# A change to a kernel

A Trainium2 kernel in raw Bass. Each change is traced through the code before it is run; then its result is given, and at the end why.

## The inputs

From the reference program:

~~~python
D_MODEL = 1024
BATCH = 1
SEQ = 256
DEPTH = 2
PLE_DIM = 256
N_MIXERS = 2
D_FF = 2816
FFN_HALF = 0.5
MLA_HEADS = 16
MLA_Q_RANK = 512
MLA_KV_RANK = 256
MLA_NOPE = 64
MLA_ROPE = 32
MLA_V = 64
ROPE_THETA = 10000.0
FOX_HEADS = 16
FOX_HEAD_DIM = 64
Q_BLOCK = 128
EPS = 1e-6
N_MLA_LAYERS = (DEPTH + N_MIXERS - 1) // N_MIXERS
N_FOX_LAYERS = DEPTH // N_MIXERS
DEPTH_2 = 1
BRANCH_W = D_MODEL // 2
POOL_WINDOWS = (2, 4, 8, 16)
N_POOL_GROUPS = len(POOL_WINDOWS)
POOL_GROUP_W = BRANCH_W // N_POOL_GROUPS
DILATED_GROUPS = ((128, 1), (512, 4), (2048, 16))
N_ATT_GROUPS = len(DILATED_GROUPS)
HEAD_DIM = 64
HEADS_PER_GROUP = BRANCH_W // HEAD_DIM
N_ATT_HEADS = N_ATT_GROUPS * HEADS_PER_GROUP
QKV_W = N_ATT_HEADS * HEAD_DIM
NUM_BUCKETS = 32
MAX_DISTANCE = 1024
IN_W = 2 * BRANCH_W + 3 * QKV_W + BRANCH_W + 2 * D_MODEL
RMS_EPS = 1e-6
NEG_INF = -1e30
_drawn_inputs = setup_inputs
def setup_inputs(seed=0):
    out = dict(first_inputs(seed))
    for name, value in second_inputs(seed + 1).items():
        if name != "x":
            out[name + "_2"] = value
    return out
def setup_inputs(seed=0):
    import zlib
    import numpy as np
    out = dict(_drawn_inputs(seed))
    spreads = {}
    factors = {'mla_g_q_lat': 3.292,
     'mla_g_qn': 3.404,
     'mla_g_kn': 3.43,
     'fox_g_qn': 3.068,
     'fox_g_kn': 2.706,
     'norm_gain_2': 3.971,
     'b_gate_2': 28.701,
     'rel_bias_2': 4.641,
     'pool_scale_2': 3.137}
    for name, (base, spread) in spreads.items():
        noise = np.random.default_rng([zlib.crc32(name.encode()), seed]).standard_normal(out[name].shape)
        drawn = base * np.exp(spread * noise) if base else spread * noise
        out[name] = __import__('jax').numpy.asarray(drawn.astype(out[name].dtype))
    for name, factor in factors.items():
        out[name] = (out[name] * factor).astype(out[name].dtype)
    return out
~~~

## The kernel

This version passes the check below. Parts that the changes do not touch are left out, as marked.

~~~python
from contextlib import ExitStack
import numpy as np
import concourse.bass as bass
from concourse import mybir
F32 = mybir.dt.float32
F32R = mybir.dt.float32r
BF16 = mybir.dt.bfloat16
I32 = mybir.dt.int32
ALU = mybir.AluOpType
ACT = mybir.ActivationFunctionType
AX = mybir.AxisListType.X
P = 128
S = 256
NT = S // P
D = 1024
DK = D // P
FF = 2816
FCH = FF // 256
PLE = 256
H = 16
QR, KVR, ROPE, NOPE = 512, 256, 32, 64
DQ = NOPE + ROPE
LAT = QR + KVR + ROPE
HD = 64
G3, H8 = 3, 8
NH2 = G3 * H8
EPS = 1e-6
RING = 4
# ... lines 29 to 40 left out
RES, RUN = 4, 64
UNITS = [(0, n) for n in range(4)] + [(1, n) for n in range(2)] + [(2, n) for n in range(2)]
NU = len(UNITS)
U_FILLS = (2 * NU, 2 * NU, 2 * NU, NU)
U_FIRST = 6
WIN_IN = [16 * sum(8 if UNITS[j][0] == 0 else 4 for j in range(i % 2, i + 1, 2)) for i in range(NU)]
B2_COMBINE = U_FIRST + 2 * NU + 2
NRUN = 7 + 2
TAB = NRUN * 128
# ... lines 50 to 58 stand in the diff
        "b2": (40, 26, tuple([n + 2 * (b == 3) for b, n in enumerate(U_FILLS)]),
               tuple([n + 2 * (b == 3) for b, n in enumerate(U_FILLS)])),
    }
    order = [("n0", "norm"), ("f0", "ffn_t"), ("n1", "norm"), ("mla", "mla"), ("n2", "norm"),
             ("f1", "ffn_p"), ("n3", "norm"), ("p0", "ple"), ("n4", "norm"), ("f2", "ffn"), ("n5", "norm"),
             ("fox", "fox"), ("n6", "norm"), ("f3", "ffn_p"), ("n7", "norm"), ("p1", "ple"), ("n8", "norm"),
# ... lines 65 to 67 left out
    at = {}
    for name, kind in order:
        at[name] = (g, q, tuple(f), tuple(r))
        dg, dq, df, dr = sizes[kind]
        g, q = g + dg, q + dq
        f = [a + b for a, b in zip(f, df)]
# ... lines 74 to 79 stand in the diff
HEADS = heads_at()
TABLE_AT = (2, 4, 6)
S_FILL = 10
OT_READS = tuple(HEADS["mla"][1][b] + H for b in range(4))
OT_FILLS = tuple(HEADS["mla"][0][b] + (H // 2, H // 2, H, H)[b] for b in range(4))
SHARE_FILLS = (2, 2, 1, 1)
# ... lines 86 to 98 left out
def build(nc, I, out):
    with ExitStack() as ctx:
        def sem(name):
            return ctx.enter_context(nc.semaphore(name))
        top = [0]
        def sb(name, shape, dt=F32):
            n = int(np.prod(shape[1:])) * (2 if dt == BF16 else 4)
            t = nc.alloc_sbuf_tensor_at(name, list(shape), dt, offset=BASE + top[0])
# ... lines 107 to 128 left out
        rstd = sb("rstd", [P, NT])
# ... lines 130 to 143 left out
        def region():
            at = [0]
            def x(name, shape, dt=F32, offset=None):
                n = int(np.prod(shape[1:])) * (2 if dt == BF16 else 4)
                o = at[0] if offset is None else offset
                at[0] = max(at[0], o + (n + 31) // 32 * 32)
                return nc.alloc_sbuf_tensor_at(name, list(shape), dt, offset=XB + o)
            return x
# ... lines 152 to 159 stand in the diff
        x = region()
        gate = x("gate", [P, NT, D])
        x = region()
        qn = x("qn", [P, NT, H * DQ])
        kn = x("kn", [P, NT, H * DQ])
        vn = x("vn", [P, NT, H * HD])
# ... lines 166 to 168 left out
        ll = x("ll", [P, 6, S], F32R)
        qkT = x("qkT", [P, 2, 2 * S], offset=o_l)
        probs = x("probs", [P, 2, 3 * P], offset=o_l + 4 * 1024)
        pT = x("pT", [P, 2, 3 * P], offset=o_l + 7 * 1024)
        sqb = x("sqb", [P, 2, H * DQ], offset=o_l + 12 * 1024)
        rt = x("rt", [P, 4, H, 16])
# ... lines 175 to 185 stand in the diff
        posi = x("posi", [P, NT], I32)
        posf = x("posf", [P, NT])
        ang = x("ang", [P, NT, 16])
        turns = x("turns", [P, NT, 16])
        rc = x("rc", [P, 2, NT, 16])
        wrap = x("wrap", [P, NT, 16])
# ... lines 192 to 203 left out
        sqf = x("sqf", [P, 2, NT, 512], offset=8 * 1024 * 5 + 16 * 1024 - 8 * 1024 + 11 * 1024)
# ... lines 205 to 213 left out
        bands = x("bands", [P, 2, 4, S], offset=o_g)
        u = x("u", [P, NT, 512], offset=o_g + 8 * 1024)
        plT = x("plT", [P, 4, S], offset=o_g + 12 * 1024)
        wp = x("wp", [P, 4, P], offset=o_g + 16 * 1024)
# ... lines 218 to 222 left out
        yah = x("yah", [P, 4, S], F32R, offset=o_t)
        yal = x("yal", [P, 4, S], F32R, offset=o_t + 4 * S * 4)
        bg = x("bg", [P, 4, 512], offset=o_t + 8 * 1024)
# ... lines 226 to 236 left out
        oraw = sb("oraw", [P, G3, H8 // 2, S])
# ... lines 238 to 244 left out
        acc_t = ctx.enter_context(nc.psum_tensor("acc", [P, NT, 2, 512], F32))
        M = ctx.enter_context(nc.psum_tensor("misc", [P, 4, 512], F32))
        scratch = nc.dram_tensor("bias_by_offset", (H8, NRUN, RUN, 128), F32, kind="Internal")
        compact = nc.dram_tensor("bias_table", (H8, TAB), F32, kind="Internal")
        decay_d = nc.dram_tensor("decay_rows", (NT, H, P), F32, kind="Internal")
        h_d = nc.dram_tensor("h_by_token", (S, D), F32, kind="Internal")
        def acc(q, t):
            return acc_t[:, t, q % 2, :]
# ... lines 253 to 268 left out
        acc_read = [sem(f"acc_read{i}") for i in range(2)]
        m_ready = [sem(f"m_ready{i}") for i in range(4)]
        m_read = [sem(f"m_read{i}") for i in range(4)]
        proj_ready = sem("proj_ready")
        h_added = sem("h_added")
        sq_done = sem("sq_done")
# ... lines 275 to 281 stand in the diff
        lh_done = sem("lh_done")
        kv_ready = sem("kv_ready")
        h_half = sem("h_half")
        out_half = sem("out_half")
        sq_half = sem("sq_half")
# ... lines 287 to 304 left out
        table_out = sem("table_out")
# ... lines 306 to 324 left out
        def acc_reads(q):
            return 2 * (q // 2) + 2
# ... lines 327 to 341 left out
        def copy_kv(eng, fill, t, n):
            src = acc(fill, t).rearrange("p (h d) -> p h d", d=NOPE + HD)
# ... lines 344 to 352 left out
        def _(sp):
# ... lines 354 to 358 left out
            def fetch(g, parts, i=0):
                room(g, i)
                for dst, src in parts:
                    sp.dma_start(dst, src).then_inc(raw_in[g % RING], 16)
            def tall(g, w, row, col, n=512):
                dst = raw[:, g % RING, 0:4 * n].rearrange("p (k n) -> p k n", k=4)
                src = w[row:row + 512, col:col + n].rearrange("(k p) n -> p k n", p=P)
                fetch(g, [(dst[:, 2 * j:2 * j + 2, :], src[:, 2 * j:2 * j + 2, :]) for j in range(2)])
            def wide(g, w, row, col=0):
                dst = raw[:, g % RING, :].rearrange("p (k n) -> p k n", k=2)
                src = w[row:row + 256, col:col + D].rearrange("(k p) n -> p k n", p=P)
                fetch(g, [(dst[:, j:j + 1, :], src[:, j:j + 1, :]) for j in range(2)])
            def gate_up(g, w, k, c, i=0):
                dst = raw[:, g % RING, :].rearrange("p (k u n) -> p k u n", k=4, u=2)
                fetch(g, [(dst[:, :, j, :], w[512 * k:512 * k + 512, bass.ds(c * 256 + j * FF, 256)]
                           .rearrange("(k p) n -> p k n", p=P)) for j in range(2)], i)
            def ffn(name, w_in, w_out):
                g0 = PLAN[name][0]
                peel = 3 if g0 == 0 else 1
# ... lines 378 to 418 left out
            for n, c in enumerate(FOX_CHUNKS):
                for k in range(2):
                    tall(g + fox_group(n) + k, I["fox_w_in"][0], 512 * k, 512 * c)
                if n == 0:
                    dst = raw[:, (g + 2) % RING, 0:DK * H].rearrange("p (k n) -> p k n", k=DK)
                    src = I["fox_w_in"][0][:, 3 * D:3 * D + H].rearrange("(k p) n -> p k n", p=P)
# ... lines 425 to 442 left out
        def rows_ready(eng, r, t):
# ... lines 444 to 447 left out
            else:
# ... lines 449 to 451 left out
                eng.wait_ge(acc_read[q % 2], acc_reads(q) - 1 + t)
# ... lines 453 to 466 left out
        FIRST_SILU = {"f0": 0, "f1": 1, "f2": 2, "f3": 3}
# ... lines 468 to 471 left out
        def _(pe):
# ... lines 473 to 478 left out
            def open_acc(q, i=0):
                if q >= 2:
                    pe.wait_ge(acc_read[q % 2], acc_reads(q - 2) + 2 * i)
            def open_tile(q, t):
                if q >= 2:
                    pe.wait_ge(acc_read[q % 2], acc_reads(q - 2) - 1 + t)
# ... lines 485 to 491 left out
            def tall_group(g, q, ah_, al_, k0, kts, n, first, last, x_wait=None):
# ... lines 493 to 505 left out
            def wide_tile(g, q, t, ah_, al_, k0, first, last, between=None, x_wait=None):
# ... lines 507 to 537 left out
            def wide_stage(g0, q, ah_, al_, kts, k_first=0, x_wait=None, between=None, tiled=False,
# ... lines 539 to 542 left out
                last = kts // 2 - 1
                for t in range(NT):
# ... lines 545 to 547 left out
                    for j in range(last + 1):
                        if t == 0 and j != by_half:
                            wait_group(g0 + j)
                        wide_tile(g0 + j, q, t, ah_, al_, k_first + 2 * j, j == 0, j == last,
                                  between if t and j == last else None, x_wait)
            def turn(b, cols, src, rows=P, m=ident):
                return pe.transpose(M[0:rows, b, cols], src, m[:, :])
# ... lines 555 to 571 left out
            def turn_half(name, t, n):
                b = 2 * t + n
                open_m(b, PLAN[name][3][b])
                for k in range(4 * n, 4 * n + 4):
                    o = (k % 4) * P
                    mm = turn(b, slice(o, o + P), h[:, t, k * P:(k + 1) * P])
# ... lines 578 to 604 left out
                            mm.then_inc(w_used, 1)
            def ffn(name, nname, r, after, r_after, with_p=None):
                g0, q0, f0, r0 = PLAN[name]
                def chunk(c, i=0):
                    q, g = q0 + c, g0 + 2 * c
                    open_acc(q, i)
# ... lines 611 to 628 stand in the diff
                    chunk(c)
                with pe.Fori(0, (FCH - peel) // 2) as i:
                    for c in range(2):
                        chunk(peel + c, i)
# ... lines 633 to 639 stand in the diff
                        for t in range(NT):
# ... lines 641 to 647 stand in the diff
                            for t in range(NT):
                                for k in range(2):
                                    mm = turn(2, slice(k * S + t * P, k * S + (t + 1) * P),
                                              p_n[:, t, k * P:(k + 1) * P])
                            mm.then_inc(m_ready[2], 1)
                    if g0 == 0 and c in TABLE_AT:
                        j = TABLE_AT.index(c)
                        pe.wait_ge(const_ready, 1)
                        open_m(3, r0[3] + j)
                        for n in range(2 if j == 2 else 1):
                            h0, c0, w = ((0, 0, 448), (0, 448, 448), (H8 * (1 + n), 896 + 128 * n, 128))[j]
                            mm = pe.matmul(M[0:H8, 3, 128 * n:128 * n + w], rb[:, h0:h0 + H8], onehot[:, c0:c0 + w],
                                           start=True, stop=True)
                        mm.then_inc(m_ready[3], 1)
            def heads(ready):
                base = HEADS["mla"][1]
                sq = PLAN["mla"][1] + S_FILL
                def turned(i):
                    ready(i)
                    tb, tn = i % 2, i // 2
                    open_m(tb, base[tb] + 2 * tn)
                    for t in range(NT):
                        turn(tb, slice(t * P, (t + 1) * P), qn[:, t, i * DQ:(i + 1) * DQ], DQ)
                    for t in range(NT):
                        mm = turn(tb, slice(S + t * P, S + (t + 1) * P), kn[:, t, i * DQ:(i + 1) * DQ], DQ)
                    mm.then_inc(m_ready[tb], 1)
                def scores(j):
                    tb, tn = j % 2, j // 2
                    pe.wait_ge(m_read[tb], base[tb] + 2 * tn + 2)
# ... lines 677 to 685 left out
                def probabilities(j):
                    pe.wait_ge(acc_read[(sq + j) % 2], acc_reads(sq + j))
                    open_m(2, base[2] + j)
# ... lines 689 to 691 left out
                def values(j):
                    pe.wait_ge(m_read[2], base[2] + j + 1)
# ... lines 694 to 766 left out
            def turn_latents(ks, fill):
                pe.wait_ge(acc_read[fill % 2], acc_reads(fill))
# ... lines 769 to 810 left out
            def mla_ready(i):
                if i % 8 == 0:
# ... lines 813 to 815 left out
                    pe.wait_ge(acc_read[fill % 2], acc_reads(fill))
# ... lines 817 to 874 left out
            def even(i):
                if i < PAIRS:
                    fill = q + fox_fill(1 if i < PAIRS // 2 else 4)
                    if i % (PAIRS // 2) == 0:
                        pe.wait_ge(acc_read[fill % 2], acc_reads(fill))
# ... lines 880 to 885 left out
                if 0 <= j < PAIRS:
                    fill = q + fox_fill(2 if j < PAIRS // 2 else 5)
                    if j % (PAIRS // 2) == 0:
                        pe.wait_ge(acc_read[fill % 2], acc_reads(fill))
# ... lines 890 to 943 left out
            for n in range(1, 6):
                fill = q + fox_fill(n)
                open_acc(fill)
                for k in range(2):
                    w = fox_group(n) + k
                    wait_group(g + w)
                    for half in range(2):
# ... lines 951 to 961 left out
                        if (w, half) == (3, 0):
                            pe.wait_ge(acc_read[(q + 1) % 2], acc_reads(q + 1))
# ... lines 964 to 1010 left out
            def even(i):
                if i < NU:
                    grp, n = UNITS[i]
                    for c in B2_QKV[grp][0:2]:
                        fill = q + B2_FILL[c]
                        pe.wait_ge(acc_read[fill % 2], acc_reads(fill))
# ... lines 1017 to 1032 left out
            def odd(i):
# ... lines 1034 to 1046 left out
                if i:
# ... lines 1048 to 1052 left out
                    pe.wait_ge(acc_read[fill % 2], acc_reads(fill))
# ... lines 1054 to 1089 left out
            for c in range(len(B2_CHUNKS)):
# ... lines 1091 to 1096 left out
                for k in range(2):
# ... lines 1098 to 1102 left out
                    if w == 1:
# ... lines 1104 to 1106 left out
                        for n in range(NT):
                            dst = M[0:1, 3, n * P:(n + 1) * P].rearrange("p (a t j) -> p a t j", a=2, t=NT)
# ... lines 1109 to 1128 left out
                if c == 11:
                    fill = q + B2_MIX
                    open_acc(fill)
                    pe.wait_ge(acc_read[(q + B2_POOL) % 2], acc_reads(q + B2_POOL))
# ... lines 1133 to 1137 left out
                if c == 12:
                    pe.wait_ge(acc_read[(q + B2_MIX) % 2], acc_reads(q + B2_MIX))
# ... lines 1140 to 1143 left out
                if c == 14:
                    turn_shares(2)
                    fill = q + B2_FILL[11]
                    pe.wait_ge(acc_read[fill % 2], acc_reads(fill))
# ... lines 1148 to 1161 left out
            pe.wait_ge(acc_read[(q + B2_YAT) % 2], acc_reads(q + B2_YAT))
# ... lines 1163 to 1188 left out
        def _(act):
            act.dma_start(ident[:, :], I["c_mats"][0]).then_inc(ident_in, 16)
            act.dma_start(gains[:, :], I["gains"]).then_inc(gains_in, 16)
            done = [2]
            def raw_at(g):
                return 32 * (g // RING + (g % RING >= 2))
            def piece(k):
                w = slice(512 * (k % 4), 512 * (k % 4) + 512)
                act.wait_ge(piece_in[k], 16)
                act.activation(wh[:, k // 4, w], raw[:, k // 4, w], ACT.Copy).then_inc(piece_hi, 1)
            def split(g, i=0):
                s, n = g % RING, columns(g)
                act.wait_ge(raw_in[s], raw_at(g) + 32 * i)
                if g >= RING:
                    act.wait_ge(w_used, g - RING + 1 + RING * i)
                act.activation(wh[:, s, 0:n], raw[:, s, 0:n], ACT.Copy).then_inc(hi_done, 1)
# ... lines 1205 to 1213 left out
            def split_to(n):
                for g in range(done[0], min(n, NGROUPS)):
                    split(g)
                done[0] = max(done[0], min(n, NGROUPS))
            def split_halves():
# ... lines 1219 to 1222 left out
                for n in range(2):
                    w = slice(n * GC // 2, (n + 1) * GC // 2)
                    act.activation(wh[:, s, w], raw[:, s, w], ACT.Copy).then_inc((hi_half, hi_done)[n], 1)
# ... lines 1226 to 1230 left out
            def round_x(name, r, t, k):
# ... lines 1232 to 1238 left out
                act.activation(x_cols(xh, r, k, t), turned(r, k, t), ACT.Copy,
                               scale=gains[:, c:c + 1]).then_inc(xh_done, 1)
            def norm(name, r, before=None, gate=False):
                for t in range(NT):
# ... lines 1243 to 1250 left out
                    if r == 1 and t:
                        split_halves()
                        squares(r, 0)
                        split_to(done[0] + 1)
                        squares(r, 1)
                        continue
                    if r != 1 and t == (0 if r else NT - 1):
                        split_to(done[0] + 1)
                    for n in (t,) if r > 1 else range(NT) if t and not r else ():
                        squares(r, n)
            def scaled(r, t):
                act.wait_ge(rstd_done, NT * r + t + 1)
                return rstd[:, t:t + 1]
            def ffn(name, r):
                g0, q0, f0, _ = PLAN[name]
                def silus(c, i=0):
                    q, g = q0 + c, g0 + 2 * c + 1
                    for t in range(NT):
                        tile_ready(act, q, t, g, i, 2)
                        if c == 0:
# ... lines 1271 to 1300 stand in the diff
                       .then_inc(ph_done, 1)
                split_to(g0 + 3 * FCH + 2)
            act.wait_ge(gains_in, 16)
            act.activation(rs[:, 0, 0:1], gains[:, 0:1], ACT.Copy)
            norm("n0", 0, lambda t: piece(DK - 1))
            ffn("f0", 0)
            norm("n1", 1)
            act.wait_ge(m_read[3], PLAN["n1"][3][3])
            act.dma_start(compact[:, :], tsb[:, :]).then_inc(table_out, 16)
            g, q, f, r = PLAN["mla"]
            split_to(g + 4)
            for t in range(NT):
# ... lines 1313 to 1315 left out
                act.activation(kpr[:, t, :], acc(q, t)[:, KVR:KVR + ROPE], ACT.Square, scale=rstd[:, t:t + 1],
                               accum_out=kss[:, t:t + 1]).then_inc(lat_sq, 1)
            def round_latents(ks):
                for k in ks:
                    act.wait_ge(m_ready[k // 2], f[k // 2] + 1)
                    c = G_QLAT + k
                    act.activation(lh[:, k, :], M[:, k // 2, (k % 2) * S:(k % 2 + 1) * S], ACT.Copy,
# ... lines 1323 to 1326 left out
            for t in range(NT):
                tile_ready(act, q + 1, t, g + 3)
                act.activation(lat[:, t, 0:QR], acc(q + 1, t), ACT.Square, scale=rstd[:, t:t + 1],
# ... lines 1330 to 1337 left out
            def square_keys(c):
                act.wait_ge(table_out, 16)
                for t in range(NT):
                    for n in range(2):
                        fill = q + MLA_KV_FILL[c] + n
                        act.wait_ge(acc_read[fill % 2], acc_reads(fill))
                    act.activation(sqb[:, t, 1024 * c:1024 * c + 512].rearrange("p (h d) -> p h d", d=NOPE),
                                   kn4[:, t, 8 * c:8 * c + 8, 0:NOPE], ACT.Square).then_inc(heads_sq, 1)
            def square_queries(c, t):
                w = slice(768 * c, 768 * c + 768)
                q = PLAN["mla"][1]
                for n in (2 * c, 2 * c + 1):
                    fill = q + MLA_Q_FILL[n]
                    act.wait_ge(acc_read[fill % 2], acc_reads(fill))
# ... lines 1352 to 1416 left out
            def round_rows(fills):
                for b in range(4):
                    act.wait_ge(m_ready[b], fills[b] + 1)
                    t = b // 2
                    act.activation(xh[:, b % 2::2, t * P:(t + 1) * P], M[:, b, :].rearrange("p (k n) -> p k n", k=4),
                                   ACT.Copy).then_inc(oh_done, 1)
# ... lines 1423 to 1458 left out
            def even(i):
                if i < PAIRS:
                    act.wait_ge(m_ready[0], hf[0] + 2 * i + 1)
                    act.activation(qTf[:, :], M[:, 0, 0:S], ACT.Copy, scale=headg[:, 2:3]).then_inc(m_read[0], 1)
                if 0 <= i - 2 < PAIRS:
                    j = i - 2
                    act.wait_ge(m_ready[3], hf[3] + 2 * j + 2)
                    act.activation(of(j), M[:, 3, 0:S], ACT.Copy).then_inc(m_read[3], 1)
            def odd(i):
                if 0 <= i - 2 < PAIRS:
                    j = i - 2
                    act.wait_ge(m_read[2], hr[2] + 2 * j + 2)
                    act.activation(oh[:, j, :], of(j), ACT.Copy).then_inc(oh_done, 1)
                j = i - 1
                if 0 <= j < PAIRS:
                    act.wait_ge(m_ready[3], hf[3] + 2 * j + 1)
                    act.activation(pTf[:, 1, :], M[:, 3, 0:3 * P], ACT.Copy).then_inc(m_read[3], 1)
# ... lines 1476 to 1487 left out
            for n, c in enumerate(FOX_CHUNKS):
# ... lines 1489 to 1500 left out
                for t in range(NT):
# ... lines 1502 to 1510 left out
                    else:
                        act.activation(vf[:, t, 512 * (c - 4):512 * (c - 3)], acc(fill, t), ACT.Copy,
                                       scale=rstd[:, t:t + 1]).then_inc(acc_read[fill % 2], 1)
                    if n == 0:
                        if t == 0:
                            act.wait_ge(acc_read[q % 2], acc_reads(q - 2))
                        act.activation(qf[:, t, 0:512], acc(q, t), ACT.Copy).then_inc(acc_read[q % 2], 1)
# ... lines 1518 to 1527 left out
            def even(i):
                if i < NU:
                    n = 256 if UNITS[i][0] == 0 else 512
                    act.wait_ge(m_ready[0], hf[0] + 2 * i + 1)
                    act.activation(qT2[:, 0:n], M[:, 0, 0:n], ACT.Copy, scale=HD ** -0.5).then_inc(m_read[0], 1)
                if i:
                    act.wait_ge(m_ready[3], hf[3] + i)
                    act.activation(pT2[:, 1, :], M[:, 3, :], ACT.Copy).then_inc(m_read[3], 1)
# ... lines 1536 to 1556 left out
            for c, (what, j) in enumerate(B2_CHUNKS):
                fill = q + B2_FILL[c]
                for k in range(2):
# ... lines 1560 to 1574 left out
                    if w == B2_COMBINE + 6:
                        pf = q + B2_YBT
                        for b in range(2):
                            act.wait_ge(acc_read[pf % 2], acc_reads(pf) - 1 + b)
                            act.activation(ybh[:, 2 * b:2 * b + 2, :], yt[:, 2 * b:2 * b + 2, :], ACT.Copy)\
                               .then_inc(oh_done, 1)
                    if k == 1:
                        for t in range(NT):
                            if what in ("q", "v"):
                                tile_ready(act, fill, t, g + w)
                                act.activation(qkv[:, j % 2, 0 if what == "q" else 2, t, :], acc(fill, t),
                                               ACT.Copy, scale=scaledp(t)).then_inc(acc_read[fill % 2], 1)
# ... lines 1587 to 1590 left out
                            elif what == "g":
                                act.wait_ge(acc_read[fill % 2], acc_reads(fill) - 1 + t)
# ... lines 1593 to 1610 left out
            for b in range(4):
# ... lines 1612 to 1615 left out
                act.activation(zh[:, b % 2::2, t * P:(t + 1) * P], M[:, b, :].rearrange("p (k n) -> p k n", k=4),
                               ACT.Copy).then_inc(oh_done, 1)
            squares(9, 0)
            for n in range(2):
                fill, cols = q + B2_OUT + n, slice(512 * n, 512 * n + 512)
                act.wait_ge(acc_read[fill % 2], acc_reads(fill))
# ... lines 1622 to 1624 left out
            act.activation(hn[:, 1, 0:512], hn[:, 1, 0:512], ACT.Copy, scale=scaled(9, 1)).then_inc(y_done, 1)
# ... lines 1626 to 1628 left out
        def _(dve):
            done = [2]
# ... lines 1631 to 1640 left out
            def split(g, i=0):
                s, n = g % RING, columns(g)
                dve.wait_ge(hi_done, g - 1 + RING * i)
                dve.tensor_tensor(wl[:, s, 0:n], raw[:, s, 0:n], wh[:, s, 0:n].bitcast(F32), ALU.subtract)\
                   .then_inc(lo_done, 1)
# ... lines 1646 to 1661 left out
            def split_to(n):
                for g in range(done[0], min(n, NGROUPS)):
                    split(g)
                done[0] = max(done[0], min(n, NGROUPS))
# ... lines 1666 to 1675 left out
            def rest_x(name, r, t, k, n):
                dve.wait_ge(xh_done, NT * DK * r + n + 1)
                c = NORM_GAIN[r] + k
                dve.scalar_tensor_tensor(x_cols(xl, r, k, t), turned(r, k, t), gains[:, c:c + 1],
                                         x_cols(xh, r, k, t).bitcast(F32),
                                         ALU.mult, ALU.subtract).then_inc(m_read[place(r, k, t)[0]], 1)
# ... lines 1682 to 1689 left out
            def pair(ap):
                return ap.rearrange("p (k n) -> p k n", k=2)
# ... lines 1692 to 1728 left out
            def rope_tables():
                dve.wait_ge(sines, 1)
                for n in range(2):
                    for t in range(NT):
                        for c, (half, fn) in enumerate(((0, 0), (1, 1), (0, 1), (1, 0))):
# ... lines 1734 to 1742 left out
            def next_norm(name, r, q, g, scale, more=1):
# ... lines 1744 to 1754 left out
                for t in range(NT):
                    residual(q, g, scale, t)
                    if t and more == 2:
                        dve.wait_ge(hi_done, done[0] - 1)
                        split_halves()
                        split_to(done[0] + 1)
                    rest(name, r, t)
                if more == 1:
                    split_to(done[0] + more)
# ... lines 1764 to 1810 stand in the diff
            dve.wait_ge(gains_in, 16)
            rest("n0", 0, 0)
            piece(DK - 1)
            rest("n0", 0, 1)
            ffn("f0", 0, "n1")
            g, q, f, r = PLAN["mla"]
            split_to(g + 4)
            for t in range(NT):
                dve.wait_ge(lat_sq, 2 * t + 2)
                dve.tensor_scalar(kpe[:, t, :], acc(q, t)[:, KVR:KVR + ROPE], scaled(1, t), None, ALU.mult)
                dve.tensor_scalar(lat[:, t, QR:QR + KVR], acc(q, t)[:, 0:KVR], rstd[:, t:t + 1], None,
                                  ALU.mult).then_inc(acc_read[q % 2], 1)
            def rest_latents(ks):
                for k in ks:
# ... lines 1825 to 1827 left out
                    e = dve.scalar_tensor_tensor(ll[:, k, :], M[:, k // 2, (k % 2) * S:(k % 2 + 1) * S],
                                                 gains[:, c:c + 1], lh[:, k, :].bitcast(F32),
                                                 ALU.mult, ALU.subtract)
                    if k % 2:
                        e.then_inc(m_read[k // 2], 1)
            def rotate(eng, x1, x2, table, tmp, ln):
                for n, (x, c) in enumerate(((x1, 0), (x2, 1), (x1, 2), (x2, 3))):
                    ln(eng.tensor_tensor(tmp[n], x, table[c], ALU.mult))
# ... lines 1836 to 1841 stand in the diff
                dve.wait_ge(lat_sq, 2 * NT + t + 1)
                dve.tensor_scalar(lat[:, t, 0:QR], acc(q + 1, t), rstd[:, t:t + 1], None, ALU.mult)\
                   .then_inc(acc_read[(q + 1) % 2], 1)
            split_to(g + 7)
            heads3 = lambda ap, d: ap.rearrange("p (h d) -> p h d", d=d)
# ... lines 1847 to 1884 left out
            dve.wait_ge(acc_read[q % 2], acc_reads(q))
# ... lines 1886 to 1899 left out
            def heads():
# ... lines 1901 to 1919 left out
                def copy_turned(j):
# ... lines 1921 to 1924 left out
                    dve.wait_ge(acc_read[(sq + j) % 2], acc_reads(sq + j))
# ... lines 1926 to 1966 left out
            def rest_rows(done, banks):
                for b in banks:
                    t = b // 2
                    dve.wait_ge(oh_done, done + b + 1)
# ... lines 1971 to 1998 left out
            def ple(name, nname, r, after):
                g, q, _, _ = PLAN[name]
                def embed(t, n, between=None):
# ... lines 2002 to 2008 left out
                    dve.wait_ge(acc_read[(q + n) % 2], acc_reads(q + n))
# ... lines 2010 to 2014 left out
                    dve.wait_ge(acc_read[fill % 2], acc_reads(fill) - 1 + t)
# ... lines 2016 to 2047 left out
            def scale_heads(m):
                n = m + m // 2
                fill = q + fox_fill(n)
                if n == 0:
                    dve.wait_ge(acc_read[fill % 2], acc_reads(fill))
# ... lines 2053 to 2077 left out
            def odd(i):
# ... lines 2079 to 2105 left out
                if 0 <= i - 2 < PAIRS:
                    j = i - 2
                    dve.wait_ge(oh_done, OH["fox"] + j + 1)
                    dve.tensor_tensor(ol[:, j, :], of(j), oh[:, j, :].bitcast(F32), ALU.subtract).then_inc(ol_done, 1)
# ... lines 2110 to 2124 left out
            for n in range(1, 6):
                m = n - n // 3
                for k in range(2):
# ... lines 2128 to 2130 left out
                    if w == 3:
                        dve.wait_ge(forget_exp, 3)
                        for t in range(NT):
                            dve.scalar_tensor_tensor(fl[:, 2, t, :], fl[:, 0, t, :], 0.0, fl[:, 1, t, :],
                                                     ALU.min, ALU.subtract).then_inc(forget_in, 1)
# ... lines 2136 to 2231 left out
            def gate_outputs():
                pf = q + B2_YBT
                dve.wait_ge(acc_ready, pf + 1)
                for b in range(2):
                    dve.wait_ge(m_read[b], B2_END[b])
                    y = yt[:, 2 * b:2 * b + 2, :]
                    dve.tensor_tensor(y, pair(acc(pf, b)), y, ALU.mult).then_inc(acc_read[pf % 2], 1)
                for b in range(2):
                    dve.wait_ge(oh_done, OH["b2"] + 4 + b + 1)
                    dve.tensor_tensor(ybl[:, 2 * b:2 * b + 2, :], yt[:, 2 * b:2 * b + 2, :],
                                      ybh[:, 2 * b:2 * b + 2, :].bitcast(F32), ALU.subtract).then_inc(yb_done, 1)
            for c, (what, j) in enumerate(B2_CHUNKS):
# ... lines 2244 to 2278 left out
                if c == 11:
                    pf = q + B2_MIX
                    for t in range(NT):
                        tile_ready(dve, pf, t, None)
                        dve.wait_ge(acc_read[(q + B2_FILL[10]) % 2], acc_reads(q + B2_FILL[10]))
# ... lines 2284 to 2305 left out
            for t in range(NT):
                for n in range(2):
# ... lines 2308 to 2312 left out
                    dve.wait_ge(acc_read[fill % 2], acc_reads(fill) - 1 + t)
# ... lines 2314 to 2342 left out
        def _(pool):
# ... lines 2344 to 2348 left out
            def inverse_rms(dst, src, n, width, signal):
                link(pool.tensor_scalar(dst, src, 1.0 / width, EPS, ALU.mult, ALU.add))
                pool.tensor_tensor(dst, dst, mhalf[:, 0:n], ALU.pow).then_inc(signal, 1)
# ... lines 2352 to 2365 left out
            pool.dma_start(bf[:, :], bass.AP(I["fox_b_f"].tensor, 0, [[0, P], [1, H]])).then_inc(small_in, 16)
            pool.dma_start(freq[:, :], bass.AP(I["c_freq"].tensor, 0, [[0, P], [1, 16]])).then_inc(small_in, 16)
# ... lines 2368 to 2374 left out
            for c in range(2):
# ... lines 2376 to 2378 left out
                for t in range(NT):
                    for n in (2 * c, 2 * c + 1):
                        fill = PLAN["mla"][1] + MLA_Q_FILL[n]
                        pool.wait_ge(acc_read[fill % 2], acc_reads(fill))
# ... lines 2383 to 2400 left out
            pool.wait_ge(table_out, 16)
# ... lines 2402 to 2407 left out
            for c in range(4):
                for t in range(NT):
# ... lines 2410 to 2414 left out
                    pool.tensor_scalar(o, o, rstd[:, t:t + 1], None, ALU.mult).then_inc(heads_rstd, 1)
# ... lines 2416 to 2428 left out
            pool.dma_start(bass.AP(h_d, 0, [[D, P], [P * D, NT], [1, D]]), h[:, :, :]).then_inc(h_out, 16)
# ... lines 2430 to 2433 left out
            for n in range(2):
                pool.dma_start(h[RUN * n:RUN * n + RUN, :, :],
                               bass.AP(h_d, n * D, [[RES * D, RUN], [2 * D, NT], [1, D]])).then_inc(hp_in, 16)
# ... lines 2437 to 2439 left out
            for i, (grp, n) in enumerate(UNITS):
# ... lines 2441 to 2444 left out
                if grp == 0:
                    for lane in range(2):
                        for al in range(2):
                            for t in range(NT):
                                o = 512 * lane + S * t
                                src = RUN * 128 * (NRUN * (2 * n + lane) + 3 - al - 2 * t) + RUN - 1
# ... lines 2451 to 2454 left out
                else:
                    if i < 6:
                        link(pool.memset(wv[:, 0:512], NEG))
                    for lane in range(2):
                        for al in range(2):
                            src = RUN * 128 * (NRUN * (4 * n + lane) + 6 + grp) + RUN - 1
# ... lines 2461 to 2470 left out
            pool.dma_start(fg[:, :], bass.AP(I["final_gain_2"].tensor, 0, [[0, P], [1, D]])).then_inc(fg_in, 16)
# ... lines 2472 to 2477 left out
            pool.tensor_tensor(rstd[:, 1:2], rstd[:, 1:2], mhalf[:, 0:1], ALU.pow).then_inc(rstd_done, 1)
# ... lines 2479 to 2509 left out
def kernel(**inputs):
# ... lines 2511 to 2525 left out
    feed, I = {}, {}
    for name, a in arrays.items():
        feed[f"in_{name}_dram"] = a
        I[name] = nc.dram_tensor(f"in_{name}_dram", a.shape, mybir.dt.from_np(a.dtype), kind="ExternalInput").ap()
# ... lines 2530 to 2533 left out
~~~

## The check

Each version is built for the chip and then run in the instruction-level simulator with its race detector on. The run must end, and the outputs must be finite and agree with the reference within bounds. A version can fail by a data race, a semaphore race, a deadlock, NaN or inf, wrong values, a read of memory that it has not written, or a refusal by the build. The simulator fills memory that was never written with NaN and refuses most reads of bytes that still belong to an earlier tile.

## Change 1, to the kernel above

~~~diff
--- before.py
+++ after.py
@@ -50,9 +50,9 @@
 def plan():
     sizes = {
         "norm": (0, 0, (1, 1, 1, 1), (4, 4, 4, 4)),
-        "ffn": (33, 13, (6, 5, 0, 0), (6, 5, 0, 0)),
-        "ffn_t": (33, 13, (6, 5, 0, G3), (6, 5, 0, G3)),
-        "ffn_p": (33, 13, (6, 5, 1, 0), (6, 5, 1, 0)),
+        "ffn": (33, 13, (0, 0, 0, 0), (0, 0, 0, 0)),
+        "ffn_t": (33, 13, (0, 0, 0, G3), (0, 0, 0, G3)),
+        "ffn_p": (33, 13, (0, 0, 1, 0), (0, 0, 1, 0)),
         "mla": (14, 12 + H, (H // 2 + 2, H // 2 + 2, H + 2, H + 1), (H + 2, H + 2, H + 2, H + 1)),
         "fox": (17, 9, (H, H, H, H + 3), (H, H, H, H + 3)),
         "ple": (5, 4, (0, 0, 0, 0), (0, 0, 0, 0)),
@@ -74,6 +74,11 @@
         r = [a + b for a, b in zip(r, dr)]
     return at, g
 PLAN, NGROUPS = plan()
+QUAD = 32
+BATCHES = ((0, 3), (3, 6), (6, 9), (9, 11))
+BATCH_PART = {3: (0, 0, 5), 4: (0, 5, 10), 5: (0, 10, 16), 6: (1, 0, 5), 7: (1, 5, 10), 8: (1, 10, 16),
+              9: (2, 0, 5), 10: (2, 5, 10), 11: (2, 10, 16), 12: (3, 0, 4), 13: (3, 4, 8), 14: (3, 8, 12), 15: (3, 12, 16)}
+EARLY_A = 2
 def heads_at():
     before = {"mla": (1, 1, 1, 0), "fox": (0, 0, 0, 3), "b2": (0, 0, 0, 2)}
     return {n: tuple([a + b for a, b in zip(PLAN[n][x], before[n])] for x in (2, 3)) for n in before}
@@ -152,8 +157,9 @@
         x = region()
         ah = x("ah", [P, 2 * FCH, S], F32R)
         al = x("al", [P, 2 * FCH, S], F32R)
+        aT = x("aT", [P, 2 * FCH, S], offset=2 * FCH * S * 4)
         sg = x("sg", [P, 2, NT, 256])
-        a_n = x("a_n", [P, 2, NT, 256])
+        a_n = x("a_n", [P, 2, NT, 768])
         p_n = x("p_n", [P, NT, PLE])
         ph = x("ph", [P, 2, S], F32R)
         pl = x("pl", [P, 2, S], F32R)
@@ -175,11 +181,11 @@
         kpe = x("kpe", [P, NT, ROPE])
         kpr = x("kpr", [P, NT, ROPE])
         x = region()
-        x("below", [P, 1], offset=2 * (2 * FCH * S * 4) + 2 * (2 * NT * 256 * 4) - 32)
+        x("below", [P, 1], offset=2 * (2 * FCH * S * 4) + 2 * NT * 256 * 4 + 2 * NT * 768 * 4 - 32)
         causal_f = x("causal_f", [P, P])
         onehot = x("onehot", [33, TAB])
         rb = x("rb", [33, NH2])
-        tsb = x("tsb", [H8, TAB])
+        tsb = x("tsb", [H8, TAB], offset=2 * (2 * FCH * S * 4) + 2 * NT * 256 * 4)
         hraw = x("hraw", [P, 4])
         rgain = x("rgain", [P, 2, ROPE])
         freq = x("freq", [P, 16])
@@ -275,7 +281,9 @@
         rstd_done = sem("rstd_done")
         xh_done = sem("xh_done")
         silu_done = sem("silu_done")
+        turned_done = sem("turned_done")
         ah_done = sem("ah_done")
+        al_done = sem("al_done")
         gate_done = sem("gate_done")
         lat_sq = sem("lat_sq")
         lat_rstd = sem("lat_rstd")
@@ -611,18 +619,6 @@
                     for k in range(2):
                         wait_group(g + k, i)
                         tall_group(g + k, q, xh, xl, 4 * k, 4, 512, k == 0, k == 1)
-                        if k == 0:
-                            turn_products(c - 1, i)
-                def turn_products(c, i=0):
-                    b, q = c % 2, q0 + c
-                    pe.wait_ge(acc_read[q % 2], acc_reads(q) + 2 * i)
-                    if r0[b] + c // 2 > 0:
-                        pe.wait_ge(m_read[b], r0[b] + c // 2 + i)
-                    for t in range(NT):
-                        for k in range(2):
-                            mm = turn(b, slice(k * S + t * P, k * S + (t + 1) * P),
-                                      a_n[:, b, t, k * P:(k + 1) * P])
-                    mm.then_inc(m_ready[b], 1)
                 peel = 3 if g0 == 0 else 1
                 first_fill(nname, r, g0, q0)
                 for c in range(1, peel):
@@ -633,7 +629,7 @@
                 q, g = q0 + FCH, g0 + 2 * FCH
                 for c in range(FCH):
                     wait_group(g + c)
-                    pe.wait_ge(m_read[c % 2], r0[c % 2] + c // 2 + 1)
+                    pe.wait_ge(al_done, FIRST_SILU[name] * FCH + c + 1)
                     if c == 0:
                         wide_first(g, q, ah, al)
                     else:
@@ -641,7 +637,6 @@
                             wide_tile(g + c, q, t, ah, al, 2 * c, False, c == FCH - 1,
                                       turn_h(after, r_after) if t and c == FCH - 1 else None)
                     if c == 0:
-                        turn_products(FCH - 1)
                         if with_p is not None:
                             open_m(2, r0[2])
                             pe.wait_ge(p_in, 16 * (with_p + 1))
@@ -1271,30 +1266,22 @@
                             scaled(r, t)
                         act.activation(sg[:, c % 2, t, :], acc(q, t)[:, 0:256], ACT.Silu,
                                        scale=rstd[:, t:t + 1]).then_inc(silu_done, 1)
-                def round_a(c, i=0):
-                    b = c % 2
-                    act.wait_ge(m_ready[b], f0[b] + c // 2 + 1 + i)
-                    act.activation(ah[:, bass.ds(i * 4 + 2 * c, 2), :],
-                                   M[:, b, :].rearrange("p (k n) -> p k n", k=2), ACT.Copy).then_inc(ah_done, 1)
-                peel = 3 if g0 == 0 else 1
-                for c in range(peel):
+                def round_a(c):
+                    batch = [n for n, (a, b) in enumerate(BATCHES) if a <= c < b][0]
+                    act.wait_ge(turned_done, len(BATCHES) * FIRST_SILU[name] + batch + 1)
+                    act.activation(ah[:, 2 * c:2 * c + 2, :], aT[:, 2 * c:2 * c + 2, :], ACT.Copy).then_inc(ah_done, 1)
+                for c in range(FCH):
                     split_to(g0 + 2 * c + 3)
-                    if c:
-                        round_a(c - 1)
+                    if c >= FCH - EARLY_A:
+                        round_a(c - FCH + EARLY_A)
                     split_to(g0 + 2 * c + 4)
                     silus(c)
                     if g0 == 0 and c == 1:
                         act.wait_ge(angles, 1)
                         act.activation(cs[:, :, :, :], rc[:, :, :, :], ACT.Sin).then_inc(sines, 1)
-                with act.Fori(0, (FCH - peel) // 2) as i:
-                    for c in range(peel, peel + 2):
-                        split(g0 + 2 * c + 2, i)
-                        round_a(c - 1, i)
-                        split(g0 + 2 * c + 3, i)
-                        silus(c, i)
-                done[0] = g0 + 2 * FCH + 2
-                split_to(g0 + 2 * FCH + 3)
-                round_a(FCH - 1)
+                for c in range(FCH - EARLY_A):
+                    split_to(g0 + 2 * FCH + c + 3)
+                    round_a(c + EARLY_A)
                 if name in ("f1", "f3"):
                     act.wait_ge(m_ready[2], f0[2] + 1)
                     act.activation(ph[:, :, :], M[:, 2, :].rearrange("p (k n) -> p k n", k=2), ACT.Copy)\
@@ -1764,47 +1751,56 @@
             def ffn(name, r, after):
                 g0, q0, f0, _ = PLAN[name]
                 base = FIRST_SILU[name] * FCH
+                def table(j):
+                    dve.wait_ge(m_ready[3], f0[3] + j + 1)
+                    w = 256 if j == 2 else 448
+                    dve.tensor_copy(tsb[:, 448 * j:448 * j + w], M[0:H8, 3, 0:w]).then_inc(m_read[3], 1)
                 def gated(c, i=0):
                     q = q0 + c
                     for t in range(NT):
                         dve.wait_ge(silu_done, NT * (base + c) + t + 1 + 4 * i)
-                        dve.scalar_tensor_tensor(a_n[:, c % 2, t, :], acc(q, t)[:, 256:512], rstd[:, t:t + 1],
+                        w = slice(256 * (c % 3), 256 * (c % 3) + 256)
+                        dve.scalar_tensor_tensor(a_n[:, (c // 3) % 2, t, w], acc(q, t)[:, 256:512], rstd[:, t:t + 1],
                                                  sg[:, c % 2, t, :], ALU.mult, ALU.mult)\
                            .then_inc(acc_read[q % 2], 1)
-                def rest_a(c, i=0):
-                    b = c % 2
-                    dve.wait_ge(ah_done, base + c + 1 + 2 * i)
-                    dve.tensor_tensor(al[:, bass.ds(i * 4 + 2 * c, 2), :], pair(M[:, b, :]),
-                                      ah[:, bass.ds(i * 4 + 2 * c, 2), :].bitcast(F32), ALU.subtract)\
-                       .then_inc(m_read[b], 1)
-                peel = 3 if g0 == 0 else 1
-                for c in range(peel):
+                def turned_blocks(n):
+                    batch, first, last = BATCH_PART[n]
+                    a, b = BATCHES[batch]
+                    if first == 0:
+                        dve.wait_ge(acc_read[(q0 + b - 1) % 2], acc_reads(q0 + b - 1))
+                    for m in range(first, last):
+                        i, o = m % 4, m // 4
+                        src = a_n[QUAD * i:QUAD * i + QUAD, batch % 2, :, 0:256 * (b - a)]
+                        dst = aT[QUAD * o:QUAD * o + QUAD, 2 * a:2 * b, :]
+                        e = dve.transpose(dst.rearrange("p c (t i r) -> p t c i r", t=NT, i=4)[:, :, :, i, :],
+                                          src.rearrange("p t (c o r) -> p t c o r", o=4, r=QUAD)[:, :, :, o, :])
+                    if last == 16:
+                        e.then_inc(turned_done, 1)
+                def rest_a(c):
+                    dve.wait_ge(ah_done, base + c + 1)
+                    dve.tensor_tensor(al[:, 2 * c:2 * c + 2, :], aT[:, 2 * c:2 * c + 2, :],
+                                      ah[:, 2 * c:2 * c + 2, :].bitcast(F32), ALU.subtract).then_inc(al_done, 1)
+                for c in range(FCH):
                     split_to(g0 + 2 * c + 3)
-                    if c:
-                        rest_a(c - 1)
+                    if c >= FCH - EARLY_A:
+                        rest_a(c - FCH + EARLY_A)
+                    if c in BATCH_PART:
+                        turned_blocks(c)
                     split_to(g0 + 2 * c + 4)
                     gated(c)
-                    if g0 == 0:
+                    if g0 == 0 and c < 3:
                         (angles_reduced, head_constants, rope_tables)[c]()
-                with dve.Fori(0, (FCH - peel) // 2) as i:
-                    for c in range(peel, peel + 2):
-                        split(g0 + 2 * c + 2, i)
-                        rest_a(c - 1, i)
-                        split(g0 + 2 * c + 3, i)
-                        gated(c, i)
-                done[0] = g0 + 2 * FCH + 2
-                split_to(g0 + 2 * FCH + 3)
-                rest_a(FCH - 1)
+                for c in range(FCH - EARLY_A):
+                    split_to(g0 + 2 * FCH + c + 3)
+                    if FCH + c in BATCH_PART:
+                        turned_blocks(FCH + c)
+                    rest_a(c + EARLY_A)
+                    if g0 == 0 and c in TABLE_AT:
+                        table(TABLE_AT.index(c))
                 if name in ("f1", "f3"):
                     dve.wait_ge(ph_done, 1 if name == "f1" else 2)
                     dve.tensor_tensor(pl[:, :, :], pair(M[:, 2, :]), ph[:, :, :].bitcast(F32), ALU.subtract)\
                        .then_inc(m_read[2], 1)
-                if g0 == 0:
-                    for j, c in enumerate(TABLE_AT):
-                        split_to(g0 + 2 * FCH + c + 3)
-                        dve.wait_ge(m_ready[3], f0[3] + j + 1)
-                        w = 256 if j == 2 else 448
-                        dve.tensor_copy(tsb[:, 448 * j:448 * j + w], M[0:H8, 3, 0:w]).then_inc(m_read[3], 1)
                 split_to(g0 + 3 * FCH + 2)
                 next_norm(after, r + 1, q0 + FCH, g0 + 3 * FCH - 1, 0.5, {"n3": 2, "n7": 2}.get(after, 1))
             dve.memset(hn[:, 1, 0:320], 0.0).then_inc(warm_set, 1)
@@ -1836,6 +1832,7 @@
                 ln(eng.tensor_tensor(x1, tmp[0], tmp[1], ALU.subtract))
                 ln(eng.tensor_tensor(x2, tmp[2], tmp[3], ALU.add))
             split_to(g + 5)
+            dve.wait_ge(table_out, 16)
             rest_latents(range(4, 6))
             split_to(g + 6)
             for t in range(NT):
~~~

### Trace

1. Hunks in order.
 - `sizes`: ffn kinds lose their fills and reads of banks 0 and 1.
 - New `QUAD`, `BATCHES`, `BATCH_PART`, `EARLY_A`.
 - `aT` is placed over `al`, and `a_n` grows from 256 to 768 wide.
 - `below` moves up and `tsb` moves over `a_n`.
 - New semaphores `turned_done` and `al_done`.
 - PE loses `turn_products`; its second-phase wait becomes `al_done`.
 - ACT is unrolled, and `round_a` reads `aT`.
 - DVE is unrolled, with transposes, an in-place `rest_a`, and `table` moved into the loop.
 - DVE gains `dve.wait_ge(table_out, 16)` before `rest_latents`.

2. Addresses. `ah` takes 22·256·4 = 22528 bytes. `al` and `aT` both take 22528..45056, `sg` runs to 49152, and `a_n` takes 2·2·768·4 = 12288 bytes, to 61440. `below` ends at 45056+4096+12288 = 61440, so `causal_f` and the later constants begin exactly where `a_n` ends. `tsb` at 49152 takes 1152·4 = 4608 bytes, up to 53760. That is inside slot 0 of `a_n` (6144 bytes). The constants end near 68.0 KB and `pl` at 67584; `sqf`, printed in the same region, already reaches 60416+8192 = 68608. The region gains no new maximum from these.

3. Is the transpose mapping right? For batch 0, `src` is partitions 32i..32i+31 viewed as [32, t=2, c=6, r=32] at feature block o. `dst` is partitions 32o.. viewed as [32, t, c, r] at token block i. Each 32x32 block sends token t·128+32i+p, feature 128c+32o+r, to partition 32o+r, chunk c, column t·128+32i+p. The removed PE turn put the same element at `k * S + t * P` in chunk 2c+k. With m = 0..15, every (i, o) pair occurs once. The parts 0-5, 5-10, 10-16, and 0-4, 4-8, 8-12, 12-16 for batch 3, cover all sixteen. Batch 3 has c = 4 chunks, 18..21, so all 22 are filled.

4. Is the operand legal? There is one SBUF input and one SBUF output, both starting on 32-partition boundaries, with both free runs multiples of 32. The VectorE page of the Trainium skill gives 32×32 block transposes from SBUF to SBUF. The two-input quadrant hazard needs two SBUF tensor inputs, and here there is only one. The page times bf16 and does not give an fp32 limit, so four-byte blocks remain a small unknown.

5. Are the `a_n` bytes written before the transposes read them? Batch 0 starts at c=3 with a wait on `acc_read` for q0+2. `gated(2)` on DVE raised that at its second tile, and earlier gates precede it on the FIFO engine. Batch 1 starts at c=6 and waits for q0+5. Batch 2 starts at c=9 and waits for q0+8. Batch 3, n=12, is second-loop c=1 and waits for q0+10. Every awaited gate was issued earlier on DVE itself, so none of these waits can hang.

6. Is a slot overwritten too early? Batch 2's `gated(6)` writes slot 0; batch 0's last part ran at c=5. `gated(9)` writes slot 1; batch 1's last part ran at c=8. Both pairs sit in order on DVE, and each later gate waits on `silu_done`, which ACT raises only after a PE fill whose second group DVE split after that last part. `sg[:, c % 2]` is rewritten by `silus(c)` only after fill q0+c is ready, and `open_acc` for that fill waits on the reads by `gated(c-2)`.

7. `turned_done`: `round_a(0)` in ACT's c=9 waits 4·k+1, given at DVE c=5. Second loop: c=0 rounds 2 (batch 0), c=1 rounds 3 (batch 1), c=4 rounds 6 (batch 2, finished at DVE second c=0), and c=7 rounds 9 (batch 3, finished at DVE second c=4). `rest_a` follows `ah_done` of the same index. `rest_a` runs for 0, 1 in the first loop and 2..10 in the second: 11 increments, matching `FIRST_SILU[name] * FCH + c + 1`.

8. In-place subtraction. `al[:, 2c]` has the same bytes as `aT[:, 2c]`. ACT has read them before `ah_done`, and DVE waits for that. The wait also closes the DVE read of its own transposes, since ACT waited for `turned_done`. Input and output addresses match element for element, and tensor_tensor has no two-port mode. PE waits on `al_done`, which also carries `ah` through the chain. Later batches write other chunks than those PE reads.

9. Ring progress after unrolling. `split(g)` with i=0 waits for `w_used` g-3 and absolute `raw_at(g)`; four groups per old trip give the same numbers. In second-loop trip c the newest group is g0+24+c, which needs group g0+20+c used. At c=8 that is the second weight's c'=6, needing `rest_a(6)`, issued at DVE c=4. At c=2 it needs c'=0, whose `rest_a(0)` ran in the first loop. The wide fills q0+11 and q0+12 need gates 9 and 10, also first-loop. No cycle appears.

10. Table copies. DVE c=2 runs `rest_a(4)` and then waits for PE's j=0 on bank 3. PE posts that at its c=2, needing `al_done` 3 and group g0+24, both earlier. PE c=4 opens bank 3 after `table(0)`; c=6 goes the same way. `tsb` overwrites slot 0, whose last reader is part 11 at DVE second c=0; parts 12..15 read slot 1. The three widths write 448+448+256 = 1152 columns.

11. After f0, who overwrites `tsb` before the DMA to `compact` has read it? Lines 166 to 168 are hidden, but `sqb` at o_l+12·1024 fits `lh` and `ll` of 6144 bytes each after o_l. With a 768-wide `lat` after `vn` (32768..38912), `ll[4:6]` would be 49152..51200, on top of `tsb`. The added wait stands before `rest_latents(range(4, 6))`. Earlier MLA writes (`lat`, `lh`, `kpe`, `kpr`) would lie outside 49152..53760. `sqb` has its printed wait in `square_keys`, and query work needs latents behind DVE's wait. ACT issues the DMA after `m_read[3]`, without needing that later DVE point, so no deadlock.

12. Bank counts. Fills and reads of banks 0 and 1 drop together with their turns, and `HEADS`, `OT_READS` and the norms derive from `PLAN`. Bank 2 keeps `with_p`; bank 3 keeps G3. The moved `p_n` overlaps `sqf` and perhaps `sqb`; its load is in hidden lines, though its later f1 and f3 use is gated by `p_in`.

13. Weighing. No certain fault is found. The riskiest new access is `tsb` living in `a_n` and then under `ll`; `dve.wait_ge(table_out, 16)` closes the latter, and the wait in `table(0)` for PE's j=0, which PE posts after `al_done` 3, closes the former. Residual risk lies in fp32 multi-block transpose support and in the hidden placements. The forecast is a pass.

Verdict before the run: it passes the check (chance of passing: 80 in 100).

### Result

The version passed the check. It also gave the right result on a Trainium2 chip.

## Why change 1 passed

A near version failed with a data race:

~~~text
RaceCondition: Single-core race (core 0)
WRITE(kpr_102) without proper synchronization with prior op READ(tsb_107) that updates table_out to 16, but this WRITE only waited on table_out >= 0. The prior op is SDMA packets on HWDGE queue of Activation (qActDynamicHW) engines 0,1,2,3,4,5,6,7 (#2 on engine 0).
Prior Instruction I-6764 : ACT DMACopy wait:S[m_read3]>=7 out=[dt.float32@bias_table_set:[[1152, 8], [1, 1152]]] in=[dt.float32@tsb_107_set:[[1152, 8], [1, 1152]]] queue=qActDynamicHW mode=Copy oob_is_err=True cce_op=AluOpType.bypass single_packet=False ant_dge_precooked=True  update:S[table_out]+=16
[cut]
~~~

From that version to this one:

~~~diff
--- before.py
+++ after.py
@@ -186,5 +186,5 @@
         onehot = x("onehot", [33, TAB])
         rb = x("rb", [33, NH2])
-        tsb = x("tsb", [H8, TAB])
+        tsb = x("tsb", [H8, TAB], offset=2 * (2 * FCH * S * 4) + 2 * NT * 256 * 4)
         hraw = x("hraw", [P, 4])
         rgain = x("rgain", [P, 2, ROPE])
@@ -1833,4 +1833,5 @@
                 ln(eng.tensor_tensor(x2, tmp[2], tmp[3], ALU.add))
             split_to(g + 5)
+            dve.wait_ge(table_out, 16)
             rest_latents(range(4, 6))
             split_to(g + 6)
~~~

The likeliest break was the new home of `tsb`. Widening `a_n` by 8192 bytes pushes `below`, and what follows it, up by as much. With no offset, `tsb` starts after `rb`, at 61440 + 512 + 4608 + 96 = 66656, and runs to 71264.

Taking `o_l` as 38912 (its line is left out; `lat` taken as 768 wide), `sqb` ends at 63488, `rt` at 67584, `kpe` at 67840 and `kpr` at 68096. So `kpr` lies under `tsb`. ACT squares into `kpr` soon after issuing `act.dma_start(compact[:, :], tsb[:, :])`, with no wait on `table_out`. The near version's message names exactly that pair: WRITE `kpr_102` against the DMA's READ of `tsb_107`, with `table_out >= 0`. The rule comes from the message: against a compute write, a DMA counts as still reading until the writing engine is synchronized with its completion, here by a wait on its semaphore; for such a write, issue order on ACT is no order.

The passing version puts `tsb` at 49152..53760, off `kpr`. On that reckoning `ll[4:6]` is 49152..51200, and `dve.wait_ge(table_out, 16)` stands before its first write. `square_keys` has its own `table_out` wait for `sqb`. That the offset without the DVE wait would race is likely, not run.

In the kernel before the change, `tsb` would have been at 58464..63072, below `kpr`.

The trace in hindsight. The forecast was right. Step 11 decided it: it placed `ll[4:6]` over `tsb` and named the added wait, and it put `kpr` outside the new range, the pair the near version met. It did not work out that the default placement would have hit `kpr`. Steps 11 and 12 rest on left-out lines: the start of `o_l`, the query squares' order and the `p_n` load. The result settles step 4's doubt: fp32 block transposes with these patterns build, and the output was right on the chip too. It also leaves no race from the `sqf`, `sqb` and `p_n` overlaps of step 12 in the simulator's run.

To carry over. When a buffer grows and shifts a region laid over another phase's buffers, recompute which later writes land on any tile an outgoing DMA still reads, and look for a wait on that DMA's semaphore before each such write.
